# A change to a kernel

A Trainium2 kernel in raw Bass. Each change is traced through the code before it is run; then its result is given, and at the end why.

## The inputs

From the reference program:

~~~python
D_MODEL = 1024
BATCH = 1
SEQ = 256
DEPTH = 2
FOX_HEADS = 4
FOX_HEAD_DIM = 64
MOBA_HEADS = 4
MOBA_HEAD_DIM = 64
MOBA_BLOCK = 256
MOBA_TOPK = 3
MOBA_Q_CHUNK = 32
MLA_HEADS = 8
MLA_NOPE_DIM = 64
MLA_ROPE_DIM = 32
MLA_V_DIM = 64
MLA_Q_RANK = 256
MLA_KV_RANK = 128
ROPE_THETA = 10000.0
T5_BUCKETS = 32
T5_MAX_DISTANCE = 128
Q_BLOCK = 128
D_FF = -(-8 * D_MODEL // (3 * 256)) * 256
RMS_EPS = 1e-6
FOX_W = FOX_HEADS * FOX_HEAD_DIM
MOBA_W = MOBA_HEADS * MOBA_HEAD_DIM
MLA_W = MLA_HEADS * MLA_V_DIM
MIX_WIDTH = FOX_W + MOBA_W + MLA_W
IN_SIZES = (FOX_W, FOX_W, FOX_W, FOX_HEADS, MOBA_W, MOBA_W, MOBA_W, MLA_Q_RANK, MLA_KV_RANK, MLA_ROPE_DIM)
IN_WIDTH = 3 * FOX_W + FOX_HEADS + 3 * MOBA_W + MLA_Q_RANK + MLA_KV_RANK + MLA_ROPE_DIM
DEPTH_2 = 4
CHUNK = 64
N_MIXERS = 3
NORM_EPS = 1e-6
N_SUBLAYER_NORMS = 6
HG_EXPAND = 128
HG_HEADS = D_MODEL // HG_EXPAND
HG_F_DIM = HG_HEADS * HG_EXPAND
HG_V_DIM = D_MODEL // HG_HEADS
HG_BLOCK = 16
HG_MID = HG_BLOCK // 2
def setup_inputs(seed=0):
    out = dict(first_inputs(seed))
    for name, value in second_inputs(seed + 1).items():
        if name != "x":
            out[name + "_2"] = value
    return out
def setup_inputs(seed=0):
    import zlib
    import numpy as np
    out = dict(_drawn_inputs(seed))
    spreads = {}
    factors = {}
    for name, (base, spread) in spreads.items():
        noise = np.random.default_rng([zlib.crc32(name.encode()), seed]).standard_normal(out[name].shape)
        drawn = base * np.exp(spread * noise) if base else spread * noise
        out[name] = __import__('jax').numpy.asarray(drawn.astype(out[name].dtype))
    for name, factor in factors.items():
        out[name] = (out[name] * factor).astype(out[name].dtype)
    return out
~~~

## The kernel

This version passes the check below. Parts that the changes do not touch are left out, as marked.

~~~python
from contextlib import ExitStack, contextmanager
import numpy as np
import concourse.bass as bass
from concourse import mybir
F32 = mybir.dt.float32
F32R = mybir.dt.float32r
U32 = mybir.dt.uint32
ALU = mybir.AluOpType
ACT = mybir.ActivationFunctionType
AXX = mybir.AxisListType.X
P = 128
S = 256
NT = S // P
D = 1024
KD = D // P
LAYERS = 2
FF = 2816
CH = 256
# ... lines 19 to 24 left out
HD = 64
# ... lines 26 to 35 left out
DIFF_LAYER, DIFF_H = 1, 8
# ... lines 37 to 42 left out
FFN_JOBS = ({"A1": GATE_JOBS[0:1], "E2": GATE_JOBS[1:2], "A2": GATE_JOBS[2:3], "E3": GATE_JOBS[3:4],
             "A3": [(0, 0)], "E4": [(0, 1), (0, 2)], "A4": [(0, 3)], "E5": [(0, 4)], "A5": [(0, 5)], "E6": [(0, 6), (0, 7)],
             "A6": [(1, 0)], "E7": [(1, 1)], "A7": [(1, 2)], "E8": [(1, 3)], "A8": [(1, 4)], "E9": [(1, 5)], "A9": [(1, 6)],
# ... lines 46 to 51 stand in the diff
SUM_ROWS = (64, 0, 96, 32)
GROUPS = {"fox": (0, 0, 256), "moba": (1, 256, 512), "mla": (2, 512, 1024)}
# ... lines 54 to 87 left out
class Steps:
# ... lines 89 to 93 left out
    def step(self, name, sem=None, by=1):
        sem = sem or self.own
        key = sem.name
        self.count[key] = self.count.get(key, 0) + by
        if name:
            self.table[name] = (sem, self.count[key], tuple(i for i, _, _ in self.loops))
        return by
# ... lines 101 to 104 left out
    def at(self, name, back=0):
        if name not in self.table:
            return 1
        sem, value, where = self.table[name]
        mine = {i: reg for i, reg, _ in self.loops}
        for i in where:
            if i not in mine:
                value += (self.trips[i] - 1) * self.per.get((i, sem.name), 0)
        if back:
            value -= back * self.per.get((self.loops[-1][0], sem.name), 0)
        for i in where:
            if i in mine:
                value = mine[i] * self.per.get((i, sem.name), 0) + value
        return value
    def units(self, value, which, ring=None):
# ... lines 120 to 126 left out
    def loop(self, name, turns, units):
        self.trips[name] = turns
        before, r, n = dict(self.count), self.r, self.n
# ... lines 130 to 139 left out
def program(nc, A, out, table, per, trips):
    ctx = ExitStack()
    with ctx:
# ... lines 143 to 151 left out
        h_hi = sb("h_hi", [P, KD, S], F32R)
        h_lo = sb("h_lo", [P, KD, S], F32R)
# ... lines 154 to 156 left out
        ones = sb("ones", [P, P])
        stat = sb("stat", [P, 4, 8])
# ... lines 159 to 163 left out
        at = [0]
        def m(shape):
            n = int(np.prod(shape))
            v = M[:, at[0]:at[0] + n]
            at[0] += n
            assert at[0] <= M.shape[1], at[0]
            names = "abcd"[:len(shape)]
            if len(shape) == 1:
                return v
            return v.rearrange(f"p ({' '.join(names)}) -> p {' '.join(names)}", **dict(zip(names[1:], shape[1:])))
        C_MIX, C_FFN, C_GROUP, C_QLAT, C_KVLAT, C_C = 0, 8, 16, 24, 26, 27
        C_MIXA, C_MIXB, C_FFNA, C_FFNB = 40, 48, 56, 64
        C_SUB = 72
        C_LB, C_GN, C_SUBLN, C_PSCALE, C_LBV, C_OML, C_SUBS = 168, 200, 202, 203, 212, 228, 244
        B = [ctx.enter_context(nc.psum_tensor(f"B{i}", [P, 512], F32)) for i in range(4)]
        Yt = ctx.enter_context(nc.psum_tensor("Y", [P, NT, D], F32))
        B += [Yt[:, i // 2, (i % 2) * 512:(i % 2) * 512 + 512] for i in range(4)]
        B = [b[:, :] for b in B]
# ... lines 182 to 184 left out
        vector_step, gpsimd_step = sem("vector_step"), sem("gpsimd_step")
# ... lines 186 to 190 left out
        unit_multiplied = sem("unit_multiplied")
# ... lines 192 to 200 left out
        def shape3(v, k):
            return v.rearrange("p (k n) -> p k n", k=k)
# ... lines 203 to 226 left out
        at[0] = 0
# ... lines 228 to 243 left out
        at[0] = 0
        dbias = m([DIFF_H, S])
        cdist = m([S])
        dq, dk = m([DIFF_H, S]), m([2 * DIFF_H, S])
        dv = m([NT, D])
# ... lines 249 to 252 left out
        o_hi = [a_hi[:, 0:2, :]] + [h_hi[:, 2 * u:2 * u + 2, :] for u in range(1, 4)]
# ... lines 254 to 265 stand in the diff
        def wrows(w, r0, k):
# ... lines 267 to 277 left out
        input_of = dict(zip(names, ["F1"] + names))
# ... lines 279 to 284 stand in the diff
        def jobs_of(p):
            return FFN_JOBS[int(p[1])] if p[0] == "F" else {}
        def job_number(p, place, i):
            before = sum(len(j) for j in FFN_JOBS[0].values()) if p == "F1" else 0
# ... lines 289 to 299 left out
        def _(sp):
# ... lines 301 to 317 left out
            def ffn(p, wgu, wdn):
                def jobs(place):
                    for n, (what, i) in enumerate(jobs_of(p).get(place, ()), job_number(p, place, 0) or 0):
# ... lines 321 to 325 left out
                        if what == "gate":
                            c = 2 * ADA_W + D
                            src = A["w_ada"][int(p[1])][2 * i * P:2 * i * P + 2 * P, c:c + D].rearrange("(k p) n -> p k n", p=P)
                            sp.dma_start(shape3(job_raw[slot], 2), src).then_inc(job_loaded[slot], 16)
# ... lines 330 to 404 left out
        def _(pe):
# ... lines 406 to 417 left out
            def stationary(o, name, ready=None, kt=KD):
                hi, lo = unit()
                for c in range(2):
                    for k in range(kt):
                        if ready and c == 0 and k % 4 == 0:
                            pe.wait_ge(vector_step, st.at(f"{ready}.h{NT - 1}.{k // 4}"))
                        s = slice(k * CH + c * P, k * CH + c * P + P)
# ... lines 425 to 433 stand in the diff
                            mm = mm3(o, lh[:, k, t * P:t * P + P], ll[:, k, t * P:t * P + P], hi[:, s], lo[:, s],
                                     k == 0, k == kt - 1)
                mm.then_inc(unit_multiplied, st.step(name, unit_multiplied))
            def into_y(name, lh, ll, first, last):
# ... lines 438 to 450 left out
            def into_y_pair(p, names, parts, first, last, before, between=0):
                units = []
                for t in range(NT):
                    for i, (lh, ll) in enumerate(parts):
                        if t == 0:
                            units.append(unit())
# ... lines 457 to 463 stand in the diff
                        mm.then_inc(tensor_step, st.step(f"{p}.y0"))
                if last:
                    st.alias(f"{p}.y1", names[1])
            def turned_input(p, t):
                pe.wait_ge(vector_step, st.at(f"{input_of[p]}.x{t}"))
                for k in range(KD):
# ... lines 470 to 475 stand in the diff
                    units.append(unit())
                    if i == 0:
                        work(*units[i], 0, p)
                    else:
                        work(*units[i], 0, None, lambda: turned_input(p, 1))
# ... lines 481 to 490 stand in the diff
                        pe.wait_ge(vector_step, st.at(f"{p}.xn{t}.{k // 4}"))
# ... lines 492 to 497 left out
            def whole_input(p):
                for t in range(NT):
                    transposes(p, xn, t)
            def first_pair(p, works, turned=False):
                units = []
                if not turned:
                    transposes(p, xn, 0)
                for i, (work, name) in enumerate(works):
                    units.append(unit())
                    work(*units[i], 0, p if i == 0 else None)
                    if i == 0 and not turned:
                        transposes(p, xn, 1)
                for i, (work, name) in enumerate(works):
                    work(*units[i], 1, p if i == 0 else None)\
                        .then_inc(unit_multiplied, st.step(name, unit_multiplied))
            def by_tokens(o, n):
                def work(hi, lo, t, ready, halfway=None):
                    for k in range(KD):
                        if halfway and k == KD // 2:
                            halfway()
                        if ready and k % 4 == 0:
                            pe.wait_ge(vector_step, st.at(f"{ready}.h{t}.{k // 4}"))
                        s = slice(k * n, k * n + n)
                        mm = mm3(o[:, t * n:t * n + n], h_hi[:, k, t * P:t * P + P], h_lo[:, k, t * P:t * P + P],
                                 hi[:, s], lo[:, s], k == 0, k == KD - 1)
                    return mm
                return work
# ... lines 525 to 539 left out
            def ffn(p, after=lambda c: None):
# ... lines 541 to 553 left out
                def last_inputs(t, i):
                    if t == 0:
                        pe.wait_ge(vector_step, st.at(f"{p}.{(names[-1], 'last')[i]}.act"))
# ... lines 557 to 583 left out
            def mixer1(l):
# ... lines 585 to 589 left out
                def at(e):
                    st.r = first + MIX_LOADS[l].index(e)
# ... lines 592 to 645 left out
                def turn(j):
                    pe.wait_ge(scalar_step, st.at(f"{p}.e{j}"))
                    if j:
                        pe.wait_ge(scalar_step, st.at(f"{p}.pT{j - 1}"))
                    for b in range(3):
                        mm = pe.transpose(B[2][:, b * P:b * P + P], ssb[:, j % 3, b * P:b * P + P], ident[:, :])
                    mm.then_inc(tensor_step, st.step(f"{p}.t{j}"))
# ... lines 653 to 759 left out
            def sum_columns(name, src, o):
                for k in range(src.shape[1] // P):
                    mm = pe.matmul(o[:, k:k + 1], src[:, k * P:k * P + P], ones[:, 0:1], start=True, stop=True)
                mm.then_inc(tensor_step, st.step(name))
            def hgrn(p):
                def stationary_unit(u, e, c):
# ... lines 766 to 775 stand in the diff
                    if c == 3:
# ... lines 777 to 781 left out
                    for h in range(2):
                        for t in range(NT):
                            ts = slice(t * P, t * P + P)
# ... lines 785 to 794 left out
                    for i in range(4):
# ... lines 796 to 800 left out
                        pe.matmul(B[bx][:, half], key_32[:, i, :], query_32[:, i, :], start=True, stop=True)
# ... lines 802 to 807 stand in the diff
                        hh = 2 * c + h
                        mm = pe.matmul(B[bs][:, 2 * P + h * P:2 * P + h * P + P], ksT[:, h, :],
# ... lines 810 to 824 left out
                def turn(g):
                    pe.wait_ge(vector_step, st.at(f"{p}.on{2 * g + 1}"))
                    if g == 0:
                        pe.wait_ge(vector_step, st.at(f"{p}.og2"))
                        pe.wait_ge(vector_step, st.at(f"{p}.S02"))
                        pe.wait_ge(vector_step, st.at(f"{p}.atm2"))
                    for t in range(NT):
                        b = hgrn_bank(t, g)
                        for k in range(4 * g, 4 * g + 4):
# ... lines 834 to 843 stand in the diff
                moving_unit(2, "v", 0)
                moving_unit(3, "g", 0)
                for c in range(1, 4):
# ... lines 847 to 860 stand in the diff
                def half(e, c):
                    b = B[{"q2": 1, "q3": 1, "q1": 1, "q0": 2, "k1": 2, "k2": 2, "k3": 2}.get(e, 0)]
                    if c == 0:
                        units[e] = unit()
                        before = {"k0": "v0", "q1": "v1", "k1": "q0", "v2": "k0", "q2": "q1", "k2": "k1", "v3": "v2",
                                  "q3": "q2", "k3": "k2"}.get(e)
                        if before:
                            pe.wait_ge(st.sem_of(f"{p}.{before}.ev"), st.at(f"{p}.{before}.ev"))
                    (moving_half if e[0] == "v" else stationary_half)(b, units[e], c, f"{p}.{e}" if c else None)
                def scores(j):
                    h, t = divmod(j, 2)
                    w = (t + 1) * P
# ... lines 873 to 879 stand in the diff
                    for g in range(2):
                        mm = pe.matmul(B[(4 if j < 12 else 0) + j % 2][:, g * S:g * S + w], dq[:, h, t * P:t * P + P],
                                       dk[:, 2 * h + g, 0:w], start=True, stop=True)
                    mm.then_inc(tensor_step, st.step(f"{p}.s{j}"))
                def turn(j):
                    t = j % 2
                    pe.wait_ge(vector_step, st.at(f"{p}.w{j}"))
                    if j >= 1:
                        pe.wait_ge(scalar_step, st.at(f"{p}.pT{j - 1}"))
                    for k in range(t + 1):
                        mm = pe.transpose(B[6 if j < 12 else 2][:, (t + k) * P:(t + k) * P + P], dw[:, t, k * P:k * P + P], ident[:, :])
                    mm.then_inc(tensor_step, st.step(f"{p}.t{j}"))
# ... lines 892 to 913 left out
                def out_tile(u, t):
# ... lines 915 to 922 left out
                    mm = into_y_tile(t, *units[u], o_hi[u], o_lo[u], u == 0, u == 3, next_of[p] if t == 1 and u == 3 else None)
                    if t:
# ... lines 925 to 931 stand in the diff
                dense = {0: ("q1a", "q1b"), 1: ("k1a",), 2: ("k1b",), 3: ("v2a", "v2b"), 4: ("q2a",), 5: ("q2b",),
# ... lines 933 to 948 left out
                for t in range(NT):
# ... lines 950 to 958 stand in the diff
                    for c in range(2):
                        for k in range(2):
                            s = slice((2 * g + k) * CH + c * P, (2 * g + k) * CH + c * P + P)
                            mm = mm3(B[g][:, c * S:c * S + S], hi[:, s], lo[:, s], h_hi[:, 2 * g + k, :],
# ... lines 963 to 1023 left out
        def _(act):
# ... lines 1025 to 1031 left out
            def copy(out, in_, scale=1.0):
                return act.activation(out, in_, ACT.Copy, scale=scale)
            def square(name, i, src):
                st.apart()
# ... lines 1036 to 1042 stand in the diff
                    to_h(p, 0)
                    act.wait_ge(st.sem_of(f"{post}.y1"), st.at(f"{post}.y1"))
# ... lines 1045 to 1060 left out
                if p:
                    to_h(p, 0)
                    if post:
# ... lines 1064 to 1069 stand in the diff
                    act.wait_ge(tensor_step, st.at(f"{p}.tr{t}.{g}"))
                    for k in range(4 * g, 4 * g + 4):
                        i = act.activation(h_hi[:, k, t * P:t * P + P],
                                           B[4 + 2 * t + k // 4][:, (k % 4) * P:(k % 4) * P + P], ACT.Identity,
                                           scale=a(k), bias=b(k) if b else 0.0)
                    i.then_inc(scalar_step, st.step(f"{p}.hh{t}.{g}"))
            def ffn(p, lead, after=lambda c: None):
                def body(tag, prev, before=True):
# ... lines 1078 to 1084 left out
                    elif folded(p):
                        act.wait_ge(gpsimd_step, st.at(f"{p}.rs"))
# ... lines 1087 to 1092 left out
                    if folded(p) and not before:
                        act.wait_ge(tensor_step, st.at(f"{p}.inverse"))
                        copy(inverse_row, B[3][:, 0:S]).then_inc(scalar_step, st.step(f"{p}.inverse.ev"))
# ... lines 1096 to 1098 left out
                    else:
                        act.wait_ge(tensor_step, st.at(f"{p}.{tag}.turned"))
# ... lines 1101 to 1115 left out
                act.wait_ge(unit_multiplied, st.at(f"{p}.last.gate"))
                if folded(p):
                    act.wait_ge(vector_step, st.at(f"{p}.last.scaled"))
                act.activation(tmp[:, 0:2 * S], gate_scaled if folded(p) else B[0], ACT.Silu).then_inc(scalar_step, st.step(f"{p}.last.silu"))
                hi(2 * D)
                act.wait_ge(vector_step, st.at(f"{p}.last.mul"))
                act.activation(h_hi[:, 0:2, :].rearrange("p a b -> p (a b)"), tmp[:, 2 * S:4 * S], ACT.Copy)\
                    .then_inc(scalar_step, st.step(f"{p}.last.ahi"))
# ... lines 1124 to 1132 left out
            def mixer1(l):
# ... lines 1134 to 1161 left out
                for k in range(3):
                    i = act.activation(a_hi[:, k, :], B[4 + k // 2][:, (k % 2) * S:(k % 2) * S + S], ACT.Copy,
                                       scale=col[:, C_QLAT + k:C_QLAT + k + 1])
# ... lines 1165 to 1195 left out
                def move_queries(g):
                    act.wait_ge(tensor_step, st.at(f"{p}.ctq{g}"))
                    copy(qcT[0:MLA_QK, 2 * g:2 * g + 2, :], shape3(B[6][0:MLA_QK, :], 2)).then_inc(scalar_step, st.step(f"{p}.cq{g}"))
# ... lines 1199 to 1245 left out
            def hgrn(p):
# ... lines 1247 to 1256 left out
                def queries(c):
# ... lines 1258 to 1260 left out
                    copy(hq[:, :, :], shape3(B[1], 2)).then_inc(scalar_step, st.step(f"{p}.q{c}.ev"))
                    follow()
                def values(c):
                    act.wait_ge(unit_multiplied, st.at(f"{p}.v{c}"))
                    copy(hv[:, :, c * CH:c * CH + CH], shape3(B[2], 2)).then_inc(scalar_step, st.step(f"{p}.v{c}.ev"))
                    follow()
                def gate(c):
                    act.wait_ge(unit_multiplied, st.at(f"{p}.g{c}"))
                    act.activation(hg[:, :, c * CH:c * CH + CH], shape3(B[3], 2), ACT.Sigmoid).then_inc(scalar_step, st.step(f"{p}.g{c}.sig"))
# ... lines 1270 to 1275 left out
                def decays(c):
# ... lines 1277 to 1283 left out
                    act.activation(f(k_r[i]), f(hd), ACT.Exp, scale=-1.0).then_inc(scalar_step, st.step(f"{p}.er{c}"))
# ... lines 1285 to 1288 left out
                def turn_keys(c):
# ... lines 1290 to 1292 left out
                    copy(f(ksT), B[3 if c == 3 else 7][:, 0:2 * P]).then_inc(scalar_step, st.step(f"{p}.ksT{c}"))
# ... lines 1294 to 1298 left out
                def turned(g):
                    for t in range(NT):
                        act.wait_ge(tensor_step, st.at(f"{p}o.tr{t}.{g}"))
                        for k in range(4 * g, 4 * g + 4):
                            i = act.activation(h_hi[:, k, t * P:t * P + P], B[hgrn_bank(t, g)][:, (k % 4) * P:(k % 4) * P + P],
                                               ACT.Identity, scale=col[:, C_GN + int(p[0]) // 3:C_GN + int(p[0]) // 3 + 1])
                        i.then_inc(scalar_step, st.step(f"{p}o.hh{t}.{g}"))
# ... lines 1306 to 1318 left out
                turned(0)
                squares(3)
# ... lines 1321 to 1332 stand in the diff
                    if j >= 2:
                        act.wait_ge(tensor_step, st.at(f"{p}.o{j - 2}"))
                    s = slice(t * P, (2 * t + 1) * P)
                    copy(dpT[:, t:2 * t + 1, :].rearrange("p a b -> p (a b)"), B[6 if j < 12 else 2][:, s]).then_inc(scalar_step, st.step(f"{p}.pT{j}"))
# ... lines 1337 to 1345 left out
                def squares(u):
                    act.wait_ge(tensor_step, st.at(f"{p}.o{4 * u + 3}"))
                    copy(do[:, :, u * CH:u * CH + CH], shape3(B[3], 2)).then_inc(scalar_step, st.step(f"{p}.oc{u}"))
# ... lines 1349 to 1351 left out
                def to_out(u):
                    act.wait_ge(tensor_step, st.at(f"{p}.oT{u}"))
                    if u == 1:
                        act.wait_ge(unit_multiplied, st.at(f"{p}.k3"))
# ... lines 1356 to 1373 stand in the diff
                    if s in (7, 11, 15):
# ... lines 1375 to 1386 left out
            def pooling(p):
                def to_group(g):
# ... lines 1389 to 1397 stand in the diff
                to_group(POOL_ORDER[3])
                for g in POOL_ORDER:
                    act.wait_ge(st.sem_of(f"{p}o.tr{g}"), st.at(f"{p}o.tr{g}"))
                    for k in (2 * g, 2 * g + 1):
                        i = act.activation(h_hi[:, k, :], B[g][:, (k % 2) * S:(k % 2) * S + S], ACT.Identity,
                                           scale=col[:, C_PSCALE + k:C_PSCALE + k + 1])
# ... lines 1404 to 1430 left out
            for h in range(4):
                copy(t5_rows[:, h, :], B[h][:, 0:T5_W]).then_inc(scalar_step, st.step("t5.ev"))
# ... lines 1433 to 1436 left out
            copy(col[:, 0:27], B[2][:, 0:27]).then_inc(scalar_step, st.step("L0.col"))
            act.wait_ge(tensor_step, st.at("V.T"))
            copy(col[:, C_SUB:C_SUB + 96], B[0][:, 0:96]).then_inc(scalar_step, st.step("V.col"))
            act.wait_ge(tensor_step, st.at("W.T"))
            copy(col[:, C_LB:C_LB + 43], B[1][:, 0:43]).then_inc(scalar_step, st.step("W.col"))
# ... lines 1442 to 1447 left out
            def between_chunks(c):
                if c == 1:
                    act.wait_ge(tensor_step, st.at("L1.T"))
                    copy(col[:, 0:27], B[2][:, 0:27]).then_inc(scalar_step, st.step("L1.col"))
# ... lines 1452 to 1473 left out
        def _(dve):
# ... lines 1475 to 1484 left out
            def ts(o, i, a, b, op0=ALU.mult, op1=ALU.add):
                return dve.tensor_scalar(o, i, a, b, op0, op1) if b is not None else \
# ... lines 1487 to 1492 stand in the diff
                    ts(xn[:, t, g * 512:g * 512 + 512], x[:, t, g * 512:g * 512 + 512], stat[:, 2, t:t + 1], None)\
                        .then_inc(vector_step, st.step(f"{p}.xn{t}.{g}"))
            def boundary(done, p, n=0, factor=1.0, lead=0):
                def post_norm(t):
# ... lines 1497 to 1500 left out
                    dve.scalar_tensor_tensor(tmp[:, :], Yt[:, t, :], stat[:, 2, 4 + t:5 + t], post[n][:, :],
                                             ALU.mult, ALU.mult)
                    dve.drain()
# ... lines 1504 to 1510 stand in the diff
                    to_h(p, 1)
# ... lines 1512 to 1537 left out
            def ffn(p, lead, after=lambda c: None):
# ... lines 1539 to 1557 left out
                def scaled(tag):
                    if folded(p):
                        dve.wait_ge(unit_multiplied, st.at(f"{p}.{tag}.gate"))
                        if tag == "second":
                            dve.wait_ge(scalar_step, st.at(f"{p}.inverse.ev"))
# ... lines 1563 to 1649 left out
                def at(e):
                    st.r = first + MIX_LOADS[l].index(e)
# ... lines 1652 to 1792 left out
            def hgrn(p):
# ... lines 1794 to 1827 left out
                def products(c):
# ... lines 1829 to 1832 left out
                    tt(flat(k_r[i]), flat(k_r[i]), flat(hk), ALU.mult).then_inc(vector_step, st.step(f"{p}.qk{c}"))
                    dve.wait_ge(scalar_step, st.at(f"{p}.e{c}"))
                    tt(flat(k_s[i]), flat(k_s[i]), flat(hk), ALU.mult).then_inc(vector_step, st.step(f"{p}.k_s{c}"))
                    tt(flat(q_i[i]), flat(e_b), flat(hq), ALU.mult).then_inc(vector_step, st.step(f"{p}.q_i{c}"))
                    dve.wait_ge(vector_step, st.at(f"{p}.q_i{c}"))
                    full = [P, 2, NHB, HB]
                    tt(q_x[i].rearrange("p a (b i) -> p a b i", i=HB),
                       q_i[i][:, :, P:2 * P].rearrange("p a (b i) -> p a b i", i=HB),
                       start_fall.unsqueeze(3).to_broadcast(full), ALU.mult).then_inc(vector_step, st.step(f"{p}.qx{c}"))
                def masked(c):
                    bi, bx = (0, 2) if c == 3 else (4, 6)
                    dve.wait_ge(tensor_step, st.at(f"{p}.a{c}"))
                    if c:
                        dve.wait_ge(tensor_step, st.at(f"{p}.o{c - 1}"))
                    dve.copy_predicated(flat(atm), intra.bitcast(U32), B[bi]).then_inc(vector_step, st.step(f"{p}.near{c}"))
                    dve.wait_ge(tensor_step, st.at(f"{p}.far{c}"))
                    dve.wait_ge(vector_step, st.at(f"{p}.near{c}"))
                    regions = (B[1 if c == 3 else 5][:, 0:2 * P], B[bx][:, 0:2 * P], B[bx][:, 2 * P:4 * P])
                    for n, (w, far) in enumerate(zip((16, 32, 64), regions)):
                        if n:
                            dve.wait_ge(vector_step, st.at(f"{p}.level{c}.{n - 1}"))
                        late = flat(atm).rearrange("p (b two j) -> p b two j", two=2, j=w)[:, :, 1, :]
                        shape = lambda v: v.rearrange("p (b j) -> p b j", j=w)
                        dve.copy_predicated(late, shape(cross[:, n, :].bitcast(U32)), shape(far)).then_inc(vector_step, st.step(f"{p}.level{c}.{n}"))
                    st.alias(f"{p}.atm{c}", f"{p}.level{c}.2")
                def state(c):
                    dve.wait_ge(tensor_step, st.at(f"{p}.s{c}"))
                    if c:
                        dve.wait_ge(tensor_step, st.at(f"{p}.o{c - 1}"))
                    ts(flat(S0), B[3 if c == 3 else 7][:, 2 * P:4 * P], 1.0, None).then_inc(vector_step, st.step(f"{p}.S0{c}"))
                def heads_of(c):
                    return ho[:, :, c * CH:c * CH + CH].rearrange("p t (h d) -> p t h d", h=2)
                def gated(c):
# ... lines 1866 to 1870 left out
                    ts(hstat[:, 4:8], hstat[:, 0:4], 1.0 / P, EPS).then_inc(vector_step, st.step(f"{p}.oms{c}"))
# ... lines 1872 to 1876 left out
                def gate(c):
                    dve.wait_ge(scalar_step, st.at(f"{p}.g{c}.sig"))
                    tt(hg[:, :, c * CH:c * CH + CH], hg[:, :, c * CH:c * CH + CH], shape3(B[3], 2), ALU.mult).then_inc(vector_step, st.step(f"{p}.g{c}.ev"))
                def turned(g):
                    gn = col[:, C_GN + layer:C_GN + layer + 1]
                    for t in range(NT):
                        dve.wait_ge(scalar_step, st.at(f"{p}o.hh{t}.{g}"))
                        for k in range(4 * g, 4 * g + 4):
                            i = dve.scalar_tensor_tensor(h_lo[:, k, t * P:t * P + P], B[hgrn_bank(t, g)][:, (k % 4) * P:(k % 4) * P + P],
                                                         gn, h_hi[:, k, t * P:t * P + P].bitcast(F32), ALU.mult, ALU.subtract)
                        i.then_inc(vector_step, st.step(f"{p}o.h{t}.{g}"))
# ... lines 1888 to 1890 left out
                for c in range(4):
# ... lines 1892 to 1902 left out
                    gate(c)
# ... lines 1904 to 1913 stand in the diff
                rest_out()
            def diff(p):
# ... lines 1916 to 1923 left out
                dve.wait_ge(gpsimd_step, st.at(f"{p}.zero"))
# ... lines 1925 to 1932 stand in the diff
                lam_init = 0.8 - 0.6 * float(np.exp(-0.3 * DIFF_LAYER))
                dve.wait_ge(scalar_step, st.at(f"{p}.lamexp"))
                tt(lam2[:, 4:5], lam2[:, 3:4], lam2[:, 2:3], ALU.subtract)
# ... lines 1936 to 1966 left out
                def normed(u):
# ... lines 1968 to 1970 left out
                    tt(v, v, r.unsqueeze(3).to_broadcast([P, NT, 2, P]), ALU.mult).then_inc(vector_step, st.step(f"{p}.on{u}"))
                def to_out(u):
# ... lines 1973 to 1980 stand in the diff
                        normed(s // 4 - 2)
# ... lines 1982 to 1996 left out
                lo(LEAD)
# ... lines 1998 to 2007 stand in the diff
                        tt(nxt[:, :, d:S], cur[:, :, d:S], cur[:, :, 0:S - d], ALU.add)
                        ts(nxt[:, :, 0:d], cur[:, :, 0:d], 1.0, None)
# ... lines 2010 to 2014 left out
                    tt(ppT[:, 2 * g:2 * g + 2, :], nxt, u, ALU.subtract).then_inc(vector_step, st.step(f"{p}.pp{g}"))
# ... lines 2016 to 2045 left out
            def lower_bounds_in():
# ... lines 2047 to 2052 left out
                for i in range(4):
                    tt(lb(i), lb(i), mx, ALU.subtract).then_inc(vector_step, st.step("lb.in"))
# ... lines 2055 to 2078 left out
            for v, even, odd in ((qf, 96, 32), (kf, HD, 0)):
                dve.memset(v[even:even + 1, 0:4:2, :], 1.0)
                dve.memset(v[odd:odd + 1, 1:4:2, :], 1.0).then_inc(vector_step, st.step("ones"))
# ... lines 2082 to 2127 left out
        def _(pool):
            st = steps(pool, gpsimd_step)
            def rms(name, after, i0, i1, n, i2=1):
# ... lines 2131 to 2133 left out
                pool.tensor_scalar(stat[:, 1, a], stat[:, 0, a], 1.0 / n, EPS, ALU.mult, ALU.add).then_inc(gpsimd_step, st.step(f"{name}.ms"))
# ... lines 2135 to 2146 left out
            def boundary(post, p):
                for t in range(NT):
                    if folded(post):
# ... lines 2150 to 2158 stand in the diff
                        d = pool.tensor_scalar(inverse_diagonal[:, t * P:t * P + P], ident[:, :], stat[:, 2, t:t + 1], 0.0, ALU.mult, ALU.add)
                    d.then_inc(gpsimd_step, st.step(f"{p}.diagonal"))
                    pool.tensor_scalar(stat[:, 3, 0:2], stat[:, 1, 0:2], EPS, 0.0, ALU.mult, ALU.add).then_inc(gpsimd_step, st.step(f"{p}.eps"))
# ... lines 2162 to 2180 left out
            def mixer1(l):
# ... lines 2182 to 2185 left out
                for n, i0, w in (("q", 0, CH), ("k", 1, P)):
                    pool.wait_ge(scalar_step, st.at(f"{p}.sqk1"))
                    st.apart()
                    pool.tensor_scalar(stat[:, 1, i0:4:2], stat[:, 0, i0:4:2], 1.0 / w, EPS, ALU.mult, ALU.add).then_inc(gpsimd_step, st.step(f"{p}.lms{n}"))
                pool.wait_ge(gpsimd_step, st.at(f"{p}.lmsk"))
                st.apart()
                pool.tensor_tensor(stat[:, 2, 0:4], stat[:, 1, 0:4], half_power[:, 0:4], ALU.pow).then_inc(gpsimd_step, st.step(f"{p}.rsl"))
# ... lines 2193 to 2375 left out
~~~

## The check

Each version is built for the chip and then run in the instruction-level simulator with its race detector on. The run must end, and the outputs must be finite and agree with the reference within bounds. A version can fail by a data race, a semaphore race, a deadlock, NaN or inf, wrong values, a read of memory that it has not written, or a refusal by the build. The simulator fills memory that was never written with NaN and refuses most reads of bytes that still belong to an earlier tile.

## Change 1, to the kernel above

~~~diff
--- before.py
+++ after.py
@@ -46,6 +46,7 @@
              "E10": [(1, 7)]},
             {"A1": GATE_JOBS[0:1], "A2": GATE_JOBS[1:2], "A3": GATE_JOBS[2:3], "A4": GATE_JOBS[3:4]})
 POOL_ORDER = (3, 2, 1, 0)
+UNSCALED_MIXERS = ('1m', '2m')
 DIFF_UNITS = ("v0", "v1", "q0", "k0", "q1", "k1", "v2", "q2", "k2", "v3", "q3", "k3")
 MIX_COLUMNS = {"uq": 2 * 768, "ukv0": 512, "ukv1": 512, "v_f": KD * (CH + 4)}
 HEADS = [("fox", h) for h in range(4)] + [("mla", h) for h in range(8)] + [("moba", h) for h in range(4)]
@@ -254,12 +255,14 @@
         o_lo = [a_lo[:, 0:2, :]] + [h_lo[:, 2 * u:2 * u + 2, :] for u in range(1, 4)]
         lamrow = m([4, HD])
         lam2 = m([16])
+        diff_row = m([S])
         do = xn
         at[0] = 0
         counts = m([4, S])
         pu = m([KD, S])
         ps_a = [m([2, S]) for _ in range(2)]
         ppT = m([KD, S])
+        pool_row = m([S])
         rows_c, rows_v, rows_w = (tmp[:, i * P:i * P + P] for i in range(3))
         def cols(w, c0, n):
             return w[:, c0:c0 + n].rearrange("(k p) n -> p k n", p=P)
@@ -279,6 +282,8 @@
         next_of = {p: n for n, p in input_of.items()}
         def folded(p):
             return p is not None and p[0] not in "MF" and p[1] in "ab"
+        def unscaled(p):
+            return folded(p) or p in UNSCALED_MIXERS
         inverse_row = xn[:, 0, 0:S]
         inverse_diagonal = xn[:, 1, 0:S]
         gate_scaled = xn[:, 0, 2 * S:4 * S]
@@ -425,9 +430,11 @@
                         mm = mm3(o[:, c * S:c * S + S], hi[:, s], lo[:, s], h_hi[:, k, :], h_lo[:, k, :],
                                  k == 0, k == kt - 1)
                 mm.then_inc(unit_multiplied, st.step(name, unit_multiplied))
-            def moving(os, name, n, lh, ll, kt, stride):
+            def moving(os, name, n, lh, ll, kt, stride, halfway=None):
                 hi, lo = unit()
                 for t in range(NT):
+                    if halfway and t:
+                        halfway()
                     for c, (o, w) in enumerate(os[t]):
                         for k in range(kt):
                             s = slice(k * stride + c * 512, k * stride + c * 512 + w)
@@ -457,7 +464,7 @@
                             st.r += between if i == 0 else 0
                         before(t, i)
                         mm = into_y_tile(t, *units[i], lh, ll, first and i == 0, last and i == 1,
-                                         next_of.get(p) if last and t == 1 and i == 1 and folded(next_of.get(p)) else None)
+                                         next_of.get(p) if last and t == 1 and i == 1 and unscaled(next_of.get(p)) else None)
                         if t:
                             mm.then_inc(unit_multiplied, st.step(names[i], unit_multiplied))
                     if last and t == 0:
@@ -470,6 +477,11 @@
                     mm = pe.transpose(B[4 + 2 * t + k // 4][:, (k % 4) * P:(k % 4) * P + P], x[:, t, k * P:k * P + P], ident[:, :])
                     if k % 4 == 3:
                         mm.then_inc(tensor_step, st.step(f"{p}.tr{t}.{k // 4}"))
+            def spread_inverse(p, bank):
+                pe.wait_ge(gpsimd_step, st.at(f"{p}.diagonal"))
+                for t in range(NT):
+                    mm = pe.matmul(bank[:, t * P:t * P + P], ones[:, :], inverse_diagonal[:, t * P:t * P + P], start=True, stop=True)
+                mm.then_inc(tensor_step, st.step(f"{p}.inverse"))
             def first_pair_folded(p, works):
                 units = []
                 for i, (work, name) in enumerate(works):
@@ -481,10 +493,7 @@
                 for i, (work, name) in enumerate(works):
                     work(*units[i], 1, p if i == 0 else None)\
                         .then_inc(unit_multiplied, st.step(name, unit_multiplied))
-                pe.wait_ge(gpsimd_step, st.at(f"{p}.diagonal"))
-                for t in range(NT):
-                    mm = pe.matmul(B[3][:, t * P:t * P + P], ones[:, :], inverse_diagonal[:, t * P:t * P + P], start=True, stop=True)
-                mm.then_inc(tensor_step, st.step(f"{p}.inverse"))
+                spread_inverse(p, B[3])
             def transposes(p, src, t, name="xn"):
                 for k in range(KD):
                     if name == "xn" and k % 4 == 0:
@@ -766,10 +775,10 @@
                     if c:
                         pe.wait_ge(st.sem_of(f"{p}.{e}{c - 1}.ev"), st.at(f"{p}.{e}{c - 1}.ev"))
                     stationary(B[u], f"{p}.{e}{c}", p if c == 0 and e == "f" else None)
-                def moving_unit(u, e, c):
+                def moving_unit(u, e, c, halfway=None):
                     if c:
                         pe.wait_ge(st.sem_of(f"{p}.{e}{c - 1}.ev"), st.at(f"{p}.{e}{c - 1}.ev"))
-                    moving([[(B[u][:, t * CH:t * CH + CH], CH)] for t in range(NT)], f"{p}.{e}{c}", CH, h_hi, h_lo, KD, CH)
+                    moving([[(B[u][:, t * CH:t * CH + CH], CH)] for t in range(NT)], f"{p}.{e}{c}", CH, h_hi, h_lo, KD, CH, halfway)
                 def scores(c):
                     bi, bx, bs = (0, 2, 3) if c == 3 else (4, 6, 7)
                     pe.wait_ge(vector_step, st.at(f"{p}.qk{c}"))
@@ -802,6 +811,8 @@
                         mm = pe.matmul(B[bx][:, 2 * P + i * P // 2:2 * P + i * P // 2 + P // 2], key_64[:, i, :], query_64[:, i, :],
                                        start=True, stop=True)
                     mm.then_inc(tensor_step, st.step(f"{p}.far{c}"))
+                def state_product(c):
+                    bs = 3 if c == 3 else 7
                     pe.wait_ge(scalar_step, st.at(f"{p}.ksT{c}"))
                     pe.wait_ge(scalar_step, st.at(f"{p}.v{c}.ev"))
                     for h in range(2):
@@ -834,10 +845,14 @@
                             mm = pe.transpose(B[b][:, (k % 4) * P:(k % 4) * P + P], ho[:, t, k * P:k * P + P], ident[:, :])
                         mm.then_inc(tensor_step, st.step(f"{p}o.tr{t}.{g}"))
                 def out_pair(u):
+                    def before(t, i):
+                        if t == 1 and i == 0 and u == 0:
+                            turn(1)
+                        if i == 0:
+                            pe.wait_ge(vector_step, st.at(f"{p}o.h{t}.{u // 2}"))
                     into_y_pair(p, (f"{p}.out{u}", f"{p}.out{u + 1}"),
                                 [(h_hi[:, 2 * v:2 * v + 2, :], h_lo[:, 2 * v:2 * v + 2, :]) for v in (u, u + 1)],
-                                u == 0, u == 2,
-                                lambda t, i: None if i else pe.wait_ge(vector_step, st.at(f"{p}o.h{t}.{u // 2}")))
+                                u == 0, u == 2, before)
                 whole_input(p)
                 stationary_unit(0, "f", 0)
                 stationary_unit(1, "q", 0)
@@ -847,14 +862,14 @@
                     stationary_unit(0, "f", c)
                     stationary_unit(1, "q", c)
                     scores(c - 1)
-                    moving_unit(2, "v", c)
+                    moving_unit(2, "v", c, lambda: state_product(c - 1))
                     outputs(c - 1)
                     moving_unit(3, "g", c)
                 scores(3)
+                state_product(3)
                 turn(0)
                 outputs(3)
                 out_pair(0)
-                turn(1)
                 out_pair(2)
             def diff(p):
                 units = {}
@@ -873,7 +888,7 @@
                     if j >= 2:
                         pe.wait_ge(vector_step, st.at(f"{p}.m{j - 2}"))
                     if j % 4 == 0:
-                        pe.wait_ge(scalar_step, st.at(f"{p}.q{j // 4}.ev"))
+                        pe.wait_ge(vector_step, st.at(f"{p}.q{j // 4}.ev"))
                         pe.wait_ge(vector_step, st.at(f"{p}.k{j // 4}.ev"))
                     if j == 12:
                         pe.wait_ge(scalar_step, st.at(f"{p}.v3.ev"))
@@ -925,7 +940,7 @@
                         mm.then_inc(unit_multiplied, st.step(f"{p}.out{u}", unit_multiplied))
                     elif u == 3:
                         mm.then_inc(tensor_step, st.step(f"{p}.y0"))
-                first_pair(p, ((by_tokens(B[0], CH), f"{p}.v0"), (by_tokens(B[1], CH), f"{p}.v1")))
+                first_pair_folded(p, ((by_tokens(B[0], CH), f"{p}.v0"), (by_tokens(B[1], CH), f"{p}.v1")))
                 for e in ("q0", "k0"):
                     half(e, 0)
                     half(e, 1)
@@ -950,9 +965,11 @@
                     out_tile(3, t)
                 st.alias(f"{p}.y1", f"{p}.out3")
             def pooling(p):
-                whole_input(p)
+                turned_input(p, 1)
                 for u in POOL_ORDER:
                     stationary(B[u], f"{p}.p{u}", p if u == POOL_ORDER[0] else None)
+                    if u == POOL_ORDER[0]:
+                        spread_inverse(p, B[4])
                 hi, lo = unit()
                 for g in POOL_ORDER:
                     pe.wait_ge(vector_step, st.at(f"{p}.pt{g}"))
@@ -1036,7 +1053,7 @@
                 act.drain()
                 act.activation(junk[:, 0:src.shape[-1]], src, ACT.Square, accum_out=stat[:, 0, i:i + 1]).then_inc(scalar_step, st.step(name))
             def boundary(post, p, prev=None, lead=0):
-                if folded(p):
+                if unscaled(p):
                     act.wait_ge(st.sem_of(f"{post}.y0"), st.at(f"{post}.y0"))
                     square(f"{post}.psq0", 4, Yt[:, 0, :])
                     hi(lead)
@@ -1064,6 +1081,13 @@
                         act.wait_ge(vector_step, st.at(f"{prev}1"))
                         square(f"{p}.sq1", 1, x[:, 1, :])
                     to_h(p, 1)
+            def by_token(out, bank):
+                for t in range(NT):
+                    mm = act.activation(out[:, t, :], bank[:, t * CH:t * CH + CH], ACT.Identity, scale=stat[:, 2, t:t + 1])
+                return mm
+            def move_inverse(p, out, bank):
+                act.wait_ge(tensor_step, st.at(f"{p}.inverse"))
+                copy(out, bank[:, 0:S]).then_inc(scalar_step, st.step(f"{p}.inverse.ev"))
             def to_h(p, t, a=None, b=None):
                 a, b = gains(p) if a is None else (a, b)
                 for g in range(2):
@@ -1321,12 +1345,9 @@
                 turned(1)
                 rest_out()
             def diff(p):
-                def move_queries(u):
-                    act.wait_ge(unit_multiplied, st.at(f"{p}.q{u}"))
-                    copy(dq[:, 2 * u:2 * u + 2, :], shape3(B[2 if u == 0 else 1], 2), scale=HD ** -0.5).then_inc(scalar_step, st.step(f"{p}.q{u}.ev"))
                 def move_values(u):
                     act.wait_ge(unit_multiplied, st.at(f"{p}.v{u}"))
-                    copy(dv[:, :, u * CH:u * CH + CH], shape3(B[1 if u == 1 else 0], 2)).then_inc(scalar_step, st.step(f"{p}.v{u}.ev"))
+                    by_token(dv[:, :, u * CH:u * CH + CH], B[1 if u == 1 else 0]).then_inc(scalar_step, st.step(f"{p}.v{u}.ev"))
                 def move_turned(j):
                     t = j % 2
                     act.wait_ge(tensor_step, st.at(f"{p}.t{j}"))
@@ -1356,18 +1377,17 @@
                     act.activation(o_hi[u], shape3(B[(7, 7, 0, 1)[u]], 2), ACT.Identity,
                                    scale=col[:, C_SUBS:C_SUBS + 1]).then_inc(scalar_step, st.step(f"{p}.ohh{u}"))
                 hi(KD * CH)
+                act.wait_ge(gpsimd_step, st.at(f"{p}.rs"))
                 move_values(0)
                 hi(KD * CH)
                 move_values(1)
+                move_inverse(p, diff_row, B[3])
                 act.wait_ge(vector_step, st.at(f"{p}.lamsum"))
                 act.activation(lam2[:, 2:4], lam2[:, 0:2], ACT.Exp).then_inc(scalar_step, st.step(f"{p}.lamexp"))
                 hi(KD * CH)
-                move_queries(0)
                 hi(KD * CH)
                 for s in range(18):
-                    if s in (1, 6, 11):
-                        move_queries(s // 5 + 1)
-                    elif s in (4, 9):
+                    if s in (4, 9):
                         move_values(s // 4 + 1)
                     if s in (8, 12, 16):
                         to_out(s // 4 - 2)
@@ -1389,9 +1409,9 @@
                     act.wait_ge(vector_step, st.at(f"{p}.pp{g}"))
                     copy(h_hi[:, 2 * g:2 * g + 2, :], ppT[:, 2 * g:2 * g + 2, :]).then_inc(scalar_step, st.step(f"{p}.pth{g}"))
                 for u in POOL_ORDER:
+                    if u == POOL_ORDER[0]:
+                        move_inverse(p, pool_row, B[4])
                     hi(KD * CH)
-                    act.wait_ge(unit_multiplied, st.at(f"{p}.p{u}"))
-                    copy(pu[:, 2 * u:2 * u + 2, :], shape3(B[u], 2)).then_inc(scalar_step, st.step(f"{p}.p{u}.ev"))
                 for g in POOL_ORDER[:3]:
                     to_group(g)
                 hi(2 * D)
@@ -1487,6 +1507,8 @@
                     dve.tensor_scalar(o, i, a, None, op0)
             def tt(o, a, b, op):
                 return dve.tensor_tensor(o, a, b, op)
+            def spread(row, parts, k=2):
+                return row[parts, :].unsqueeze(1).to_broadcast([parts.stop - parts.start, k, S])
             def pre(p, t):
                 dve.wait_ge(gpsimd_step, st.at(f"{p}.rs{t}"))
                 for g in range(2):
@@ -1504,7 +1526,7 @@
                     dve.scalar_tensor_tensor(x[:, t, :], tmp[:, :], factor, x[:, t, :], ALU.mult, ALU.add)\
                         .then_inc(vector_step, st.step(f"{done}.x{t}"))
                 post_norm(0)
-                if folded(p):
+                if unscaled(p):
                     lo(lead)
                     to_h(p, 0)
                     post_norm(1)
@@ -1904,10 +1926,10 @@
                     follow()
                     if c:
                         normed(c - 1)
+                masked(3)
+                state(3)
+                turned(0)
                 lo(2 * D)
-                masked(3)
-                turned(0)
-                state(3)
                 gated(3)
                 normed(3)
                 turned(1)
@@ -1925,8 +1947,13 @@
                 def move_keys(u):
                     dve.wait_ge(unit_multiplied, st.at(f"{p}.k{u}"))
                     b = B[0 if u == 0 else 2]
-                    ts(dk[0:HD, 4 * u:4 * u + 4:2, :], shape3(b[0:HD, :], 2), 1.0, None)
-                    ts(dk[HD:P, 4 * u + 1:4 * u + 4:2, :], shape3(b[HD:P, :], 2), 1.0, None).then_inc(vector_step, st.step(f"{p}.k{u}.ev"))
+                    tt(dk[0:HD, 4 * u:4 * u + 4:2, :], shape3(b[0:HD, :], 2), spread(diff_row, slice(0, HD)), ALU.mult)
+                    tt(dk[HD:P, 4 * u + 1:4 * u + 4:2, :], shape3(b[HD:P, :], 2), spread(diff_row, slice(HD, P)), ALU.mult)\
+                        .then_inc(vector_step, st.step(f"{p}.k{u}.ev"))
+                def move_queries(u):
+                    dve.wait_ge(unit_multiplied, st.at(f"{p}.q{u}"))
+                    dve.scalar_tensor_tensor(dq[:, 2 * u:2 * u + 2, :], shape3(B[2 if u == 0 else 1], 2), HD ** -0.5,
+                                             spread(diff_row, slice(0, P)), ALU.mult, ALU.mult).then_inc(vector_step, st.step(f"{p}.q{u}.ev"))
                 lo(KD * CH)
                 lo(KD * CH)
                 lo(KD * CH)
@@ -1973,8 +2000,12 @@
                     dve.wait_ge(scalar_step, st.at(f"{p}.ohh{u}"))
                     dve.scalar_tensor_tensor(o_lo[u], shape3(B[(7, 7, 0, 1)[u]], 2), col[:, C_SUBS:C_SUBS + 1],
                                              o_hi[u].bitcast(F32), ALU.mult, ALU.subtract).then_inc(vector_step, st.step(f"{p}.oh{u}"))
+                dve.wait_ge(scalar_step, st.at(f"{p}.inverse.ev"))
+                move_queries(0)
                 move_keys(0)
                 for s in range(19):
+                    if s in (1, 6, 11):
+                        move_queries(s // 5 + 1)
                     if s in (3, 7, 12):
                         move_keys((s + 1) // 4)
                     if s in (8, 12, 16):
@@ -1998,10 +2029,14 @@
             def pooling(p):
                 dve.wait_ge(vectors_loaded, st.at(f"{p}.const"))
                 def pooled(g, last):
-                    dve.wait_ge(scalar_step, st.at(f"{p}.p{g}.ev"))
                     if last is not None:
                         dve.wait_ge(vector_step, st.at(f"{p}.pp{last}"))
+                    else:
+                        dve.wait_ge(scalar_step, st.at(f"{p}.inverse.ev"))
+                    dve.wait_ge(unit_multiplied, st.at(f"{p}.p{g}"))
                     u = cur = pu[:, 2 * g:2 * g + 2, :]
+                    tt(u, shape3(B[g], 2), spread(pool_row, slice(0, P)), ALU.mult).then_inc(vector_step, st.step(f"{p}.p{g}.ev"))
+                    dve.wait_ge(vector_step, st.at(f"{p}.p{g}.ev"))
                     d, i = 1, 0
                     while d < POOL_WINDOWS[g]:
                         nxt = ps_a[i % 2]
@@ -2150,9 +2185,9 @@
                         folded_rms(post, t)
                     elif post:
                         rms(f"{post}.prs{t}", f"{post}.psq{t}", 4 + t, 5 + t, D)
-                    if p and not folded(p):
+                    if p and not unscaled(p):
                         rms(f"{p}.rs{t}", f"{p}.sq{t}", t, t + 1, D)
-                if folded(p):
+                if unscaled(p):
                     rms(f"{p}.rs", f"{p}.sq1", 0, 2, D)
                     pool.wait_ge(gpsimd_step, st.at(f"{p}.rs"))
                     for t in range(NT):
~~~

### Trace

**1. The diff, hunk by hunk.**
- `UNSCALED_MIXERS = ('1m', '2m')`; `unscaled(p)` widens `folded(p)`.
- New SBUF rows `diff_row`, `pool_row`, 256 fp32 each, cut from `M`.
- `moving` and `moving_unit` gain `halfway`; `state_product` is split from `scores` and runs between the two token tiles of the v unit.
- `into_y_pair` gives the next stage's first transposes to unscaled stages; `spread_inverse(p, bank)` is factored out (B[3], or B[4] in pooling).
- `out_pair` runs `turn(1)` at `t == 1, i == 0, u == 0`.
- diff: `first_pair_folded`; q moves go from ScalarE to VectorE; v moves scale by `stat[:, 2, t]`; k moves by `diff_row`.
- pooling: `turned_input(p, 1)`; p moves go to VectorE with `pool_row`.
- hgrn on VectorE: `masked(3)`, `state(3)`, `turned(0)`, then `lo(2 * D)`.
- The ScalarE, VectorE and GpSimd boundaries test `unscaled`.

**2. Algebra.** The transposed x is multiplied by the gain only. `rs` belongs to one token. v has tokens on partitions, so `scale=stat[:, 2, t:t + 1]` over `bank[:, t * CH:...]` fits. q, k and pooling have tokens on the free axis, and `ones.T @ diag(rs)` puts the token row on every partition. q takes HD^-0.5 times rs, k takes rs. Both projections are linear before the scaling, so the values agree.

**3. First transposes.** Does every tile get turned once? The preceding FFN's last `into_y_tile` receives `next_of` once `unscaled` holds, which is the t=0 turn. `first_pair_folded` calls `turned_input(p, 1)` in the second work, and `by_tokens` accepts `halfway`. Pooling calls `turned_input(p, 1)` directly. The banks are 4,5 and 6,7, and each turn waits on `{input_of[p]}.x{t}`, which follows the read of Yt. Both tiles are covered.

**4. Diagonal and rs.** GpSimd writes `xn[:, 1, 0:S]` under `if unscaled(p)` after `{p}.rs`; PE waits `{p}.diagonal`. The per-tile `rms(f"{p}.rs{t}")` is skipped for the same p. ScalarE waits `{p}.rs` before `move_values(0)`. In diff `do = xn` overlaps the diagonal, but `squares(0)` waits `{p}.o3`, which PE issues after the inverse product; matmuls complete in program order by the Trainium skill's TensorE page. `folded_rms(post, t)` still tests `folded`, false for a mixer, so post norms keep their old form.

**5. Inverse banks.** diff: B[3] is read by `move_inverse`. The q, k and v halves use banks 0, 1 and 2. B[3] is next seen as the o bank, after `pT` steps that follow `inverse.ev` on ScalarE. Pooling: B[4] held tile-0 transposes. The first `stationary` waits `{p}.h1.0` and `{p}.h1.1`, which follow the reads of tile 0, so the overwrite is ordered. The later Y write comes through `pp` and `pth`, after `inverse.ev`.

**6. Could ScalarE in pooling wait for an inverse that needs its own next `hi`?** `move_inverse` precedes the first `hi(KD * CH)`, while PE runs unit p3 before the inverse. If that `hi` served p3, the two would block. Diff shows how the stages count: the old ScalarE ran one `hi(KD * CH)` before `move_values(0)`, yet `first_pair` takes both units before finishing v0. So at least one unit must be split ahead, as `lead` does. Pooling's numbers agree: with two units ahead, four `hi(KD * CH)`, then `hi(2 * D)` of output size, fit p1, p0, the group unit, out3 and out2. The call giving `lead` is left out; the counts favour no cycle.

**7. diff handshakes.** `scores(j)` for j = 0, 4, 8, 12 waits `q{j // 4}.ev` on `vector_step`; other waits use `st.sem_of`. VectorE moves q0 before the loop, q1 at s=1, q2 at s=6, q3 at s=11. PE finishes q1b at step 0 and q2b at step 5, the one-step lag that `move_keys` already has (k1b at 2, move at 3). q2 in B[1] waits `q1.ev`; k1 in B[2] waits `q0.ev`. Scores j=12 and j=13 reuse B[0] and B[1] after `q3.ev` and `v3.ev`. The `lo` calls in this loop are left out, so whether q1 is split before s=1 is not visible.

**8. Operands.** `tt(dk[HD:P...], b[HD:P], spread(diff_row, slice(HD, P)))` has shapes [64, 2, 256], one PSUM input, and starts at partition 64 throughout. `scalar_tensor_tensor` for q has one PSUM input and an immediate. Pooling's `tt` likewise takes one PSUM input, and `p{g}.ev` is waited before the window sums. All are legal.

**9. Lifetime of rs in diff.** `move_values(2)` and `(3)` read `stat[:, 2, 0:2]` at s=4 and s=9. `squares(0)` runs at s=7, and where its statistics go is in left-out lines. If its statistics reuse `stat` columns 0 or 1, v3 would be scaled wrongly or raced. The printed lines show a separate `hstat` only for hgrn. This is unresolved.

**10. hgrn split.** For c=1, PE order is scores(0), v1 tile 0, state_product(0), v1 tile 1, outputs(0). It writes B[7] while v uses B[2], and waits `ksT0` and `v0.ev`. The old order needed ksT before v1 too, so ScalarE must already copy it before waiting on v1. A new dependency appears: the v1 unit must be split before `s0`. If VectorE reached `state(0)` before that `lo`, it would hang; those loop lines are left out. At c=3, `state_product(3)` follows `scores(3)` with no unit between.

**11. hgrn tail.** VectorE: `masked(3)` needs a3, far3 and o2; `state(3)` needs s3; `turned(0)` needs turn(0), all issued before any out unit. `lo(2 * D)` follows, then `gated(3)` on outputs(3). `turn(1)` waits `on3`. The old `turn(1)` followed all of `out_pair(0)`, so both its splits already had to precede `turned(1)`; moving it earlier removes demands. Its banks were usable while Y tile 0 and tile 1 were both occupied, hence outside 4 to 7, and `on3` covers their readers.

**12. Space.** Each row adds 1 KiB per partition to its own layout of M. Pooling reaches 1024+2048+1024+2048+256 = 6400 words, below diff's first 10496. Diff's total cannot be formed.

**13. Weighing.** No printed line gives a certain fault. The riskiest new read is `stat[:, 2, t]` at s=9, which no printed line closes; next come the unseen split orders. The new PSUM use of B[4] is closed by the `h1` waits. A pass is the likelier outcome, with deadlock or a stat overwrite as the main alternatives.

Verdict before the run: it passes the check (chance of passing: 70 in 100).

### Result

The version failed with a data race.

~~~text
RaceCondition: Single-core race (core 0)
READ(h_hi) without proper synchronization with prior op WRITE(h_hi) which is Activation instruction #1074, but this READ is only synchronized with Activation instructions through #1071.
Prior Instruction I-15501 : ACT Activation wait:S[vector_step]>=572 out=[dt.float32r@h_hi_set+1536:[[2048, 128], [1, 512]]] in=[dt.float32@M_set+5632:[[19932, 128], [1, 512]], 0, 1, 0] func=ActivationFunctionType.Copy  update:S[scalar_step]++1
Current Instruction I-10556 :  PE Matmult out=[dt.float32@B0_set:[[512, 128], [1, 256]]] in=[dt.float32r@h_hi_set+1536:[[2048, 128], [1, 256]], dt.float32r@w_hi0_set+1536:[[2080, 128], [1, 128]]] start_tensor_calc=False stop_tensor_calc=False tile_size=(128, 128) tile_position=(0, 0) 
~~~

## Trying a fix

The message names an ACT copy from `M` + 5632 into `h_hi` + 1536 and a PE matmul that reads `h_hi` + 1536 into `B0`. In pooling, `ppT` starts at 1024 + 2048 + 1024 = 4096, and 4096 + 6 * 256 = 5632, so the copy is `to_group(3)` writing `h_hi[:, 6:8, :]`. The matmul is k = 6 of unit `p0`, the last in `POOL_ORDER`. The change removed ScalarE's `act.wait_ge(unit_multiplied, st.at(f"{p}.p{u}"))` together with the copy into `pu`. VectorE's new wait covers only its own group, so `pp3` needs `p3` alone, while `p2`, `p1` and `p0` still read every k of `h_hi`. ScalarE must wait for `p0` before its first `to_group`. One wait there covers all four groups and leaves the moves on VectorE.

~~~diff
--- before.py
+++ after.py
@@ -1413,4 +1413,5 @@
                         move_inverse(p, pool_row, B[4])
                     hi(KD * CH)
+                act.wait_ge(unit_multiplied, st.at(f"{p}.p{POOL_ORDER[3]}"))
                 for g in POOL_ORDER[:3]:
                     to_group(g)
~~~

The wait puts every `h_hi` write of `to_group` after `p0`, the last projection to read it. The matching `h_lo` writes likely follow `pth`. All four `hi(KD * CH)` calls still precede the wait, as they preceded the old wait on `p0`, so it should add no cycle. No space or semaphore count changes. The remaining risk is a later fault in pooling or the stages after it that this race hid. Chance of passing: 86 in 100.

The patched version passed the check.

The run confirms the cure in the simulator; the patched version was not run on a chip. Nothing needed is given up: group 3 is written first, and p0's last matmuls read its slices of `h_hi`, so in this order the writes cannot start before p0 ends, and the moves stay on VectorE. "`pp3` needs `p3` alone" is false: through `inverse.ev` it also needs the inverse product. That the `h_lo` writes follow `pth` is a guess at left-out lines, marked "likely".

## Why change 1 failed

The rule is that a compute engine's write into a buffer that is reused in place has to be ordered after every earlier read of the same bytes by another engine, by a wait or a chain of waits. Before the change, ScalarE's wait on `{p}.p{u}` for every u, needed for its copies into `pu`, also protected `h_hi`. One wait on p0 suffices because the Trainium skill's TensorE page says that matmuls complete in program order.

On a chip, unordered engines could give p0 pooled data in place of its input; harm there follows from the code, not run.

The trace in hindsight. Step 1 listed "p moves go to VectorE" but no step listed the waits removed with them. Steps 5, 6 and 8 checked B[4], the split order and operand shapes in pooling; none asked who still reads `h_hi` when `to_group(3)` writes it. Step 5 used `pp` and `pth` as ordering without tracing `pp3` back to the PE products it needs. The deleted line `act.wait_ge(unit_multiplied, st.at(f"{p}.p{u}"))`, beside the kept `copy(h_hi[...])`, showed the gap. Step 13's "No printed line gives a certain fault" passed over this: no printed wait orders the write behind p0, and the message shows that no left-out line does either. Its naming of deadlock or a `stat` overwrite as the main alternatives, and its expectation of a pass, were wrong.

The deadlock doubts of steps 6, 7 and 10 and the `stat` doubt of step 9 concern lines the patched version also has, and it passed the check with them.

To carry over. When a wait is removed, with a copy that moves to another engine or for any other reason, check every later access that it also ordered, on its own engine or on an engine that waits for that one. Here that was the in-place reuse of `h_hi` while later matmul units still read it.
